# A change to a kernel

A Trainium2 kernel in raw Bass. Each change is traced through the code before it is run; then its result is given, and at the end why.

## The inputs

From the reference program:

~~~python
D_MODEL = 1024
BATCH = 1
SEQ = 512
DEPTH = 1
PLE_DIM = 256
SGU_WIDTH = D_MODEL
SGU_CHUNK = 128
SGU_GROUPS = 8
SGU_GROUP_WIDTH = SGU_WIDTH // SGU_GROUPS
V_DIM = 128
MLA_HEADS = D_MODEL // V_DIM
QK_NOPE = 128
QK_ROPE = 64
QK_DIM = QK_NOPE + QK_ROPE
Q_LORA = 384
KV_LORA = 256
ROPE_THETA = 10000.0
Q_BLOCK = 128
N_EXPERTS = 64
N_GROUPS = 8
EXPERTS_PER_GROUP = N_EXPERTS // N_GROUPS
TOPK_GROUPS = 4
TOP_K = 8
EXPERT_FF = 256
SHARED_FF = 256
ROUTED_SCALE = 2.5
NORM_EPS = 1e-6
LN_EPS = 1e-5
NEG_INF = -1e30
kernel_name = 'hybrid_sgu_mla_moe_block'
_drawn_inputs = setup_inputs
def setup_inputs(seed: int = 0) -> dict:
    key = jax.random.key(seed)
    ks = iter(jax.random.split(key, 48))
    f32 = jnp.float32
    L = DEPTH
    def nrm(shape, fan_in):
        return jax.random.normal(next(ks), shape, f32) * (fan_in ** -0.5)
    def gain(shape):
        return 1.0 + 0.05 * jax.random.normal(next(ks), shape, f32)
    def small(shape, s):
        return s * jax.random.normal(next(ks), shape, f32)
    in_width = sum(_in_sizes())
    x = jax.random.normal(next(ks), (BATCH, SEQ, D_MODEL), f32)
    p = jax.random.normal(next(ks), (L, BATCH, SEQ, PLE_DIM), f32)
    offsets = jax.random.randint(next(ks), (BATCH, 1), 0, 4096, dtype=jnp.int32)
    positions = offsets + jnp.arange(SEQ, dtype=jnp.int32)[None, :]
    return {
        'x': x,
        'p': p,
        'positions': positions,
        'g_mix': gain((L, D_MODEL)),
        'w_in': nrm((L, D_MODEL, in_width), D_MODEL),
        'sgu_ln_g': gain((L, SGU_WIDTH)),
        'sgu_ln_b': small((L, SGU_WIDTH), 0.02),
        'sgu_w': nrm((L, SGU_GROUPS, SGU_CHUNK, SGU_CHUNK), SGU_CHUNK),
        'sgu_b': small((L, SGU_GROUPS, SGU_CHUNK), 0.02),
        'mla_g_qa': gain((L, Q_LORA)),
        'mla_w_qb': nrm((L, Q_LORA, MLA_HEADS * QK_DIM), Q_LORA),
        'mla_g_kva': gain((L, KV_LORA)),
        'mla_w_kvb': nrm((L, KV_LORA, MLA_HEADS * (QK_NOPE + V_DIM)), KV_LORA),
        'qk_g_q_nope': gain((L, QK_NOPE)),
        'qk_g_k_nope': gain((L, QK_NOPE)),
        'qk_g_q_rope': gain((L, QK_ROPE)),
        'qk_g_k_rope': gain((L, QK_ROPE)),
        'w_o': nrm((L, D_MODEL, D_MODEL), D_MODEL),
        'g_ffn': gain((L, D_MODEL)),
        'w_router': nrm((L, D_MODEL, N_EXPERTS), D_MODEL),
        'b_router': small((L, N_EXPERTS), 0.01),
        'w_exp_gate': nrm((L, N_EXPERTS, D_MODEL, EXPERT_FF), D_MODEL),
        'w_exp_up': nrm((L, N_EXPERTS, D_MODEL, EXPERT_FF), D_MODEL),
        'w_exp_down': nrm((L, N_EXPERTS, EXPERT_FF, D_MODEL), EXPERT_FF),
        'w_sh_gate': nrm((L, D_MODEL, SHARED_FF), D_MODEL),
        'w_sh_up': nrm((L, D_MODEL, SHARED_FF), D_MODEL),
        'w_sh_down': nrm((L, SHARED_FF, D_MODEL), SHARED_FF),
        'g_ple_in': gain((L, D_MODEL)),
        'w_ple_gate': nrm((L, D_MODEL, D_MODEL), D_MODEL),
        'w_ple_proj': nrm((L, PLE_DIM, D_MODEL), PLE_DIM),
        'g_ple_out': gain((L, D_MODEL)),
    }
def setup_inputs(seed=0):
    import zlib
    import numpy as np
    out = dict(_drawn_inputs(seed))
    spreads = {}
    factors = {'qk_g_q_rope': 2.764, 'g_ple_in': 8.0, 'g_ple_out': 2.88}
    for name, (base, spread) in spreads.items():
        noise = np.random.default_rng([zlib.crc32(name.encode()), seed]).standard_normal(out[name].shape)
        drawn = base * np.exp(spread * noise) if base else spread * noise
        out[name] = jnp.asarray(drawn.astype(out[name].dtype))
    for name, factor in factors.items():
        out[name] = (out[name] * factor).astype(out[name].dtype)
    return out
~~~

## The kernel

This version passes the check below. Parts that the changes do not touch are left out, as marked.

~~~python
import concourse.bass as bass
from concourse import mybir
from contextlib import ExitStack
import numpy as np
def hybrid_block_kernel(nc, a, out):
    F32, F32R, BF16 = mybir.dt.float32, mybir.dt.float32r, mybir.dt.bfloat16
    I32, U32 = mybir.dt.int32, mybir.dt.uint32
    ALU, ACT, AX = mybir.AluOpType, mybir.ActivationFunctionType, mybir.AxisListType
    P = 128
    SEQ, D = a["x"].shape[1], a["x"].shape[2]
    NT, KD = SEQ // P, D // P
    PLE = a["p"].shape[3]
    G = a["sgu_w"].shape[1]
# ... lines 14 to 17 left out
    E = a["w_router"].shape[2]
    FF = a["w_exp_gate"].shape[3]
    NG, TOPG, TOPK = 8, 4, 8
# ... lines 21 to 28 left out
    RING = 4
    WGU, WDN = KD * 2 * FF, KF * D
    WEXP = WGU + WDN
    NS = 104
    NPASS_MAX = -(-SEQ // NS)
    Q_LOOP = (E - 8) // RING
    h2_dram = nc.dram_tensor("h2_rows", (SEQ, D), F32, kind="Internal").ap()
    pn_dram = nc.dram_tensor("ple_rows", (SEQ, D), F32, kind="Internal").ap()
    y_dram = nc.dram_tensor("expert_rows", (SEQ * TOPK, D), F32, kind="Internal").ap()
    ctx = ExitStack()
    with ctx:
        def sb(name, width, dt=F32):
            return ctx.enter_context(nc.sbuf_tensor(name, [P, width], dt))
# ... lines 42 to 46 left out
        def sem(name):
            return ctx.enter_context(nc.semaphore(name))
        def v2(t, at, x, y):
            return t[:, at:at + x * y].rearrange("p (x y) -> p x y", x=x)
# ... lines 51 to 54 left out
        hT_, hT_r_ = sb2("hT", KD * SEQ)
        hT = v2(hT_, 0, KD, SEQ)
        V = v3(hT_, 0, NT, H, VD)
        hT_hi = v2(hT_r_, 0, KD, SEQ)
        win, win_r = sb2("win", 2 * 4096)
        ya_ = sb("ya", NT * D)
        ya = v2(ya_, 0, NT, D)
        xg = [ya_[:, i * D:(i + 1) * D] for i in range(2)]
        yo = [ya_[:, (2 + i) * D:(3 + i) * D] for i in range(2)]
        arena, arena_r = sb2("arena", RING * WEXP)
        base = 0
# ... lines 66 to 98 left out
        otmp = [arena[:, o_otmp + i * P:o_otmp + (i + 1) * P] for i in range(2)]
        lng, lnb = arena[:, o_sq:o_sq + D], arena[:, o_sq + D:o_sq + 2 * D]
        kpeT = arena[:, o_kpeT:o_kpeT + SEQ]
        tabq = [v2(arena, o_tab + i * NT * HR, NT, HR) for i in range(4)]
        tabk = [v2(arena, o_tab + (4 + i) * NT * HR, NT, HR) for i in range(4)]
        wpj = v2(arena, 0, PLE // P, D)
        pT = v2(arena, PLE // P * D, PLE // P, SEQ)
        o_psq = PLE // P * (D + SEQ)
        mT = [[v2(arena_r, WEXP + (2 * part + i) * D, KD, P) for i in range(2)] for part in range(2)]
        z2 = 2 * WEXP
        gffn, gpo = arena[:, z2:z2 + D], arena[:, z2 + D:z2 + 2 * D]
        h2s = [arena[:, z2 + (2 + i) * D:z2 + (3 + i) * D] for i in range(4)]
        wgu = [arena[:, r * WEXP:r * WEXP + WGU].rearrange("p (g k f) -> p k g f", g=2, k=KD)
# ... lines 112 to 118 stand in the diff
        S_all = work[:, 0:SEQ].bitcast(BF16)
        S_ = [S_all[:, i * SEQ:(i + 1) * SEQ].rearrange("p (t q) -> p t q", t=NT)
              for i in range(2)]
# ... lines 122 to 128 left out
        kprot = v3(work, 512, NT, 2, ROPE)
        ang = [v2(work, D + i * P, NT, HR) for i in range(6)]
        h3 = [work[:, i * D:(i + 1) * D] for i in range(2)]
# ... lines 132 to 138 stand in the diff
        rank = v2(rank_, 0, E, NT)
        wr = sb("wr", KD * E)
        brt = sb("brt", E)
        sm = sb("small", 208)
        smi = sb("smalli", 8, I32)
        NSMALL = 4
        gidx = [sb(f"gidx{i}", 1, U32) for i in range(4)]
        sidx = [sb(f"sidx{i}", 1, U32) for i in range(2)]
        slots = [sm[:, 180 + 3 * i:183 + 3 * i] for i in range(4)]
        wt = [z[:, 2:3] for z in slots]
        rows = sb("rows", P)
# ... lines 150 to 156 left out
        posf, gmix, gple, bsp = col["positions"], col["g_mix"], col["g_ple_in"], col["sgu_b"]
# ... lines 158 to 160 left out
        addc = sm[:, 36:38]
# ... lines 162 to 168 left out
        nb_i = smi[0:1, 6:7]
# ... lines 170 to 181 left out
        MT = work[0:E, 0:SEQ]
# ... lines 183 to 185 left out
        bank = [ctx.enter_context(nc.psum_tensor(f"bank{i}", [P, 512], F32)) for i in range(8)]
# ... lines 187 to 190 left out
        win_ready = [sem(f"win_ready{i}") for i in range(2)]
# ... lines 192 to 194 left out
        tr_done, tr_free = sem("tr_done"), [sem(f"tr_free{i}") for i in range(2)]
# ... lines 196 to 208 left out
        h2_n, h2_st, pn_st = sem("h2_n"), sem("h2_stored"), sem("pn_stored")
        rt_logit, rt_score, m_ready = sem("rt_logit"), sem("rt_score"), sem("m_ready")
        rk_done, ks_done, rank_ready, R_ready, nb_ready = sem("rk_done"), sem("ks_done"), sem("rank_ready"), sem("R_ready"), sem("nb_ready")
        sh_gu, sh_silu, sh_a, sh_at, sh_aT, sh_dn, sh_y = (sem(f"sh_{n}") for n in ("gu", "silu", "a", "at", "aT", "dn", "y"))
        held = sem("held")
# ... lines 214 to 216 left out
        sel_ready, tab_done, tab_sum, idx_ready = sem("sel_ready"), sem("tab_done"), sem("tab_sum"), sem("idx_ready")
        gath = [sem(f"gathered{i}") for i in range(2)]
        scat = [sem(f"scattered{i}") for i in range(2)]
# ... lines 220 to 228 stand in the diff
        T_M = T_K + H
        T_H2 = T_M + 2 * NT
        T_P = T_H2 + 2 * (NT - 1)
        T_MT = T_P + PLE // P + 2
        T_H3 = T_MT + 2
        assert T_H3 % 2 == 0 and T_H2 % 2 == 0
        P_SGU, P_Q, P_KV, P_WO, P_PLE = 40, 48, 64, 80, 88
        W_Q, W_KV, W_WO, W_SHDN, W_SHGU, W_GATE = 10, 14, 18, 20, 21, 22
        def chunk_width(w):
            return (QL, KVL + ROPE)[w] if w < 2 else 512
        def win_at(w):
            return (w % 2) * 4096
# ... lines 241 to 248 left out
        def win_count(w):
            return 16 * (w // 2 + 1) + (16 if w % 2 and w >= W_SHGU else 0)
        def T_h2(t):
            return T_H2 + 2 * t if t < NT - 1 else T_P + PLE // P
        def step_T(s):
            return T_Q + 3 * (s + 1) if s < 4 else T_K + 2 * (s - 3)
# ... lines 255 to 260 stand in the diff
        block = ctx.enter_context(nc.Block())
        @block.sync
        def _(sp):
            for t in range(NT):
                sp.dma_start(x[:, t, :], a["x"][0, t * P:(t + 1) * P, :]).then_inc(ld_x[t], 16)
            def free(w):
                if w < W_SHDN:
                    sp.wait_ge(pj_done, last_P(w))
                else:
                    sp.wait_ge(sh_gu if w == W_SHGU else sh_dn, NT)
            def chunk(w, dst, src):
                if w >= 2:
                    free(w - 2)
                sp.dma_start(dst, src).then_inc(win_ready[w % 2], 16)
# ... lines 275 to 300 left out
            sp.wait_ge(ya_add, NA)
            sp.wait_ge(kp_rot, 1)
            sp.dma_start(gffn, bc(a["g_ffn"][0], D)).then_inc(ld_late, 16)
            sp.dma_start(gpo, bc(a["g_ple_out"][0], D)).then_inc(ld_late, 16)
            sp.dma_start(pbuf, a["p"][0, 0].rearrange("(t q) n -> q t n", q=P)).then_inc(ld_p, 16)
            sp.dma_start(wpj, a["w_ple_proj"][0].rearrange("(k p) n -> p k n", p=P)).then_inc(ld_pj, 16)
            free(W_SHGU - 2)
            for g, name in enumerate(("w_sh_gate", "w_sh_up")):
                at0 = win_at(W_SHGU) + g * KD * FF
                sp.dma_start(win[:, at0:at0 + KD * FF],
                             a[name][0].rearrange("(p k) f -> p (k f)", p=P)).then_inc(win_ready[1], 16)
# ... lines 312 to 314 left out
            for i in range(4):
                sp.wait_ge(pj_free[i], P_PLE // 4 + 2)
            expert(0, 0)
            expert(3, 3)
            sp.wait_ge(h2_st, 16 * NT)
            sp.wait_ge(tr_done, T_MT)
            sp.wait_ge(ple_n, NT)
# ... lines 322 to 325 left out
            with sp.Fori(1, E // RING) as q:
                for r in range(RING):
                    sp.wait_ge(dn_done, q * RING + (r - RING + 1))
                    expert(q * RING + r, r, one=False)
            sp.wait_ge(nb_ready, 1)
            n_pass = sp.value_load(nb_i, min_val=1, max_val=NPASS_MAX)
            with sp.If(n_pass > 1):
                with sp.Fori(1, n_pass) as b:
                    with sp.Fori(0, E // RING) as q:
                        for r in range(RING):
                            sp.wait_ge(dn_done, b * E + q * RING + (r - RING + 1))
                            expert(q * RING + r, r, one=False)
# ... lines 338 to 353 stand in the diff
            def link(ins):
                steps[0] += 1
                ins.then_inc(pool_step, 1)
                pool.wait_ge(pool_step, steps[0])
# ... lines 358 to 360 left out
            pool.memset(tri[:, :], 1.0)
            link(pool.memset(ones[:, :], 1.0))
            for m in (ident, identb):
                pool.affine_select(out=m[:, :], in_=m[:, :], compare_op=ALU.not_equal, fill=1.0, base=0,
                                   pattern=[[-1, P]], channel_multiplier=1)
            pool.affine_select(out=negmask[:, :], in_=negmask[:, :], compare_op=ALU.is_ge, fill=-BIG, base=0,
                               pattern=[[-1, P]], channel_multiplier=1)
            pool.affine_select(out=tri[:, :], in_=tri[:, :], compare_op=ALU.is_ge, fill=0.0, base=-1,
                               pattern=[[1, P]], channel_multiplier=-1).then_inc(const_pool, 1)
# ... lines 370 to 374 left out
            pool.affine_select(out=wsp, in_=wsp, compare_op=ALU.is_ge, fill=0.0, base=0,
                               pattern=[[0, G], [-1, P]], channel_multiplier=1).then_inc(wsp_m, 1)
            pool.wait_ge(ld_small, 16 * NSMALL)
            link(pool.tensor_scalar(gqr[:, :], gqr[:, :], SCALE, None, ALU.mult))
            pool.wait_ge(sincos, 2)
            for tab, g in ((tabq, gqr), (tabk, gkr)):
                for i, (trig, half) in enumerate(((ang[4], 0), (ang[5], 1), (ang[4], 1), (ang[5], 0))):
                    gain = g[:, half * HR:(half + 1) * HR].unsqueeze(1).broadcast_to([P, NT, HR])
                    last = pool.tensor_tensor(tab[i], trig, gain, ALU.mult)
            link(last)
            pool.memset(addc[:, 0:1], 4096.0)
            pool.memset(addc[:, 1:2], float(4096 * TOPK))
            pool.iota(pcol, pattern=[[0, 1]], base=0, channel_multiplier=1,
# ... lines 388 to 394 stand in the diff
                    return z.unsqueeze(2).broadcast_to([P, NT, 2, HR]) if len(z.shape) == 3 else z
                t1, t2 = rt
                for d, s1, s2, i1, i2, op in ((dst1, src1, src2, 0, 1, ALU.subtract),
                                              (dst2, src2, src1, 2, 3, ALU.add)):
                    pool.tensor_tensor(t1, full(s1), full(tab[i1]), ALU.mult)
                    link(pool.tensor_tensor(t2, full(s2), full(tab[i2]), ALU.mult))
                    last = pool.tensor_tensor(d, t1, t2, op)
                    if d is dst1:
# ... lines 403 to 409 left out
            for t in range(NT):
                pool.wait_ge(ln_x, t + 1)
                link(pool.tensor_tensor(vbuf[:, t, :], vbuf[:, t, :], lng, ALU.mult))
                pool.tensor_tensor(vbuf[:, t, :], vbuf[:, t, :], lnb, ALU.add).then_inc(ln_v, 1)
            for c in range(4):
# ... lines 415 to 417 left out
                else:
                    pool.wait_ge(tr_done, step_T(c - 1))
# ... lines 420 to 424 left out
            for n in range(NA):
# ... lines 426 to 428 left out
                pool.tensor_tensor(dst, dst, otmp[n % 2], ALU.add).then_inc(ya_add, 1)
                (c, k), low_part = divmod(n // 2, KD), n % 2
                if n == 0:
                    pool.wait_ge(tr_done, T_K)
                if k == 0 and not low_part:
                    pool.wait_ge(win_ready[c], win_count(W_WO + c))
                w_ = v2(win, win_at(c), KD, 512)[:, k, :]
                if not low_part:
                    pool.tensor_copy(wo_hi[c][k], w_).then_inc(wo_hi_r, 1)
                else:
                    pool.wait_ge(wo_hi_r, n // 2 + 1)
                    pool.tensor_tensor(v2(win_r, win_at(c), KD, 512)[:, k, :], w_, wo_hi[c][k].bitcast(F32),
                                       ALU.subtract).then_inc(wo_lo_r, 1)
            for t in range(NT):
                pool.wait_ge(ple_n, t + 1)
                pool.dma_start(pn_dram[t * P:(t + 1) * P, :], ya[:, t, :]).then_inc(pn_st, 16)
            pool.wait_ge(pn_st, 16 * NT)
# ... lines 446 to 462 stand in the diff
                pool.sem_inc(held, 1)
                pool.indirect_dma_start(y_dram, bass.IndirectOffsetOnAxis(sidx[j % 2][0:NS, 0:1], 0),
                                        yo[j % 2][0:NS], None,
                                        bounds_check=last_row, oob_is_err=False).then_inc(scat[j % 2], 16)
            def step(b, q, j):
                if q is not None or 1 <= j <= E:
# ... lines 469 to 476 stand in the diff
                        step(b, q, j)
                for j in range(E - 3, E + 1):
# ... lines 479 to 488 stand in the diff
                act.dma_start(dst, src).then_inc(ld_small, 16)
            act.dma_start(pos_i, a["positions"][0].rearrange("(t p) -> t p", p=P)).then_inc(ld_pos, 16)
# ... lines 491 to 502 left out
            def hT_evac(t):
                for T in (T_H + 2 * t, T_H + 2 * t + 1):
                    act.wait_ge(tr_done, T + 1)
                    act.activation(hT_hi[:, 4 * (T % 2):4 * (T % 2) + 4, t * P:(t + 1) * P],
                                   bank[4 + T % 2][:, :].rearrange("p (k q) -> p k q", k=4), ACT.Copy).then_inc(hT_hi_ready, 1)
            def split(w):
                n = chunk_width(w)
                act.wait_ge(win_ready[w % 2], win_count(w))
                for k in range(KD):
                    if w >= 1:
                        act.wait_ge(whi_used, KD * (w - 1) + k + 1)
                    act.activation(whi_r[:, k, 0:n], v2(win, win_at(w), KD, n)[:, k, :], ACT.Copy,
                                   scale=gmix[:, k:k + 1]).then_inc(hi_ready, 1)
# ... lines 516 to 528 left out
            def evac(w, t):
                act.wait_ge(pj_done, 4 * w + t + 1)
                b_ = bank[t]
# ... lines 532 to 542 left out
                elif w < 4:
                    act.activation(vbuf[:, t, half], b_[:, :], ACT.Gelu_apprx_tanh).then_inc(pj_free[t], 1)
                elif w < 6:
                    act.activation(ya[:, t, half], b_[:, :], ACT.Gelu_apprx_tanh).then_inc(pj_free[t], 1)
# ... lines 547 to 564 left out
            for i in range(2):
                T = T_WSP + i
# ... lines 567 to 569 left out
            for k in range(KQ + KKV + 1):
                T = T_LAT + k
# ... lines 572 to 577 left out
            for s in range(9):
                if s < 8:
                    for t in range(NT):
# ... lines 581 to 589 left out
                        b_ = bank[n % 4]
# ... lines 591 to 600 left out
                if 1 <= s <= 4:
                    c = s - 1
                    for h in range(2):
                        T = T_Q + 3 * c + h
# ... lines 605 to 626 left out
            def mT_evac(t):
                for half in range(2):
                    T = T_M + 2 * t + half
# ... lines 630 to 644 left out
            def ple_evac(n):
                t, half = divmod(n, 2)
                act.wait_ge(pj_done, P_PLE + n + 1)
                b_ = bank[(P_PLE + n) % 4]
# ... lines 649 to 658 left out
            for k in range(PLE // P):
                T = T_P + k
                act.wait_ge(tr_done, T + 1)
                act.activation(pT[:, k, :], bank[4 + T % 2][:, :], ACT.Copy).then_inc(tr_free[T % 2], 1)
# ... lines 663 to 671 left out
            for m in range(NT + 1):
# ... lines 673 to 680 left out
                if m >= 1:
# ... lines 682 to 684 left out
                    act.activation(aT[(m - 1) % 2], bank[4][:, 0:FF].rearrange("p (k q) -> p k q", k=KF),
                                   ACT.Copy).then_inc(sh_aT, 1)
            act.wait_ge(pn_st, 16 * NT)
            act.wait_ge(nb_ready, 1)
            n_pass = act.value_load(nb_i, min_val=1, max_val=NPASS_MAX)
            def step(b, q, j):
# ... lines 691 to 696 left out
                if not free or 1 <= j <= E:
# ... lines 698 to 701 left out
                    act.activation(aT[n % 2], bank[4][:, 0:FF].rearrange("p (k q) -> p k q", k=KF),
                                   ACT.Copy).then_inc(at_ready, 1)
                if not free or 0 <= j + 1 < E:
                    act.wait_ge(xt_done, at(b, q, 1, j + 2))
                    act.activation(xgT[:, 0:4, :], bank[0][:, :].rearrange("p (k q) -> p k q", k=4),
                                   ACT.Copy).then_inc(xta, 1)
                if not free or 1 <= j <= E:
# ... lines 709 to 712 left out
                    act.activation(yo[n % 2][:, 0:512], bank[6][:, :], ACT.Copy).then_inc(yA, 1)
            with act.Fori(0, n_pass) as b:
# ... lines 715 to 717 left out
                    for j in range(5, 5 + RING):
                        step(b, q, j)
                for j in range(E - 3, E + 1):
# ... lines 721 to 726 stand in the diff
                    if t >= 1:
                        act.wait_ge(g_x, 2 * (t - 1) + half + 1)
                    act.activation(gt[:, half * 512:(half + 1) * 512], bank[2 * (t % 2) + half][:, :],
                                   ACT.Sigmoid).then_inc(g_sig, 1)
            for t in range(NT):
                act.wait_ge(yt_red, t + 1)
                if t >= 2:
                    act.wait_ge(tr_done, T_H3 + 2 * (t - 1))
# ... lines 735 to 740 stand in the diff
        @block.vector
        def _(dve):
            steps = [0]
            def link(ins):
                steps[0] += 1
                ins.then_inc(dve_step, 1)
                dve.wait_ge(dve_step, steps[0])
            def mean(dst, src, n, eps):
                return dve.tensor_scalar(dst, src, 1.0 / n, eps, ALU.mult, ALU.add)
            def rep(z, shape, axis):
                return z.unsqueeze(axis).broadcast_to(shape)
            def half_T(T):
                return bank[4 + T % 2][:, :].rearrange("p (k q) -> p k q", k=4)
# ... lines 754 to 759 left out
            def h_evac(t):
                for half in range(2):
                    T = T_H + 2 * t + half
# ... lines 763 to 768 left out
                    last.then_inc(tr_free[T % 2], 1)
            def split(w):
                n = chunk_width(w)
                for k in range(KD):
                    dve.wait_ge(hi_ready, KD * w + k + 1)
                    dve.scalar_tensor_tensor(v2(win_r, win_at(w), KD, n)[:, k, :], v2(win, win_at(w), KD, n)[:, k, :],
                                             gmix[:, k:k + 1], whi_r[:, k, 0:n].bitcast(F32), ALU.mult, ALU.subtract).then_inc(lo_ready, 1)
            for t in range(NT):
# ... lines 777 to 780 left out
                dve.tensor_scalar(hst[t], x[:, t, :], st[3][:, t:t + 1], None, ALU.mult).then_inc(rms_x, 1)
# ... lines 782 to 840 left out
            for s in range(9):
# ... lines 842 to 850 left out
                if 1 <= s <= 4:
                    T = T_Q + 3 * (s - 1) + 2
                    dve.wait_ge(tr_done, T + 1)
                    dve.tensor_copy(qrT[:, s - 1, :], bank[4 + T % 2][:, :]).then_inc(tr_free[T % 2], 1)
                elif s >= 5:
                    for h in range(2):
                        T = T_K + 2 * (s - 5) + h
# ... lines 858 to 885 left out
            def mT_low(t):
                for half in range(2):
                    T = T_M + 2 * t + half
                    dve.wait_ge(mT_hi, 2 * t + half + 1)
                    ks = slice(4 * half, 4 * half + 4)
# ... lines 891 to 916 left out
            def sh_hidden(m):
                dve.wait_ge(sh_silu, m + 1)
                if m >= 2:
                    dve.wait_ge(sh_at, m - 1)
                hidden(m, None).then_inc(sh_a, 1)
# ... lines 922 to 965 left out
            for i in range(3):
                part = Rv[:, :, :, 6 + i].rearrange("p e t -> p t e")
# ... lines 968 to 976 left out
            for t in range(NT):
                dve.scalar_tensor_tensor(ya[:, t, :], ya[:, t, :], st[7][:, t:t + 1], gpo,
                                         ALU.mult, ALU.mult).then_inc(ple_n, 1)
# ... lines 980 to 992 left out
            for i in range(2):
                T = T_MT + i
                dve.wait_ge(tr_done, T + 1)
                dve.tensor_copy(MT[:, i * 256:(i + 1) * 256], bank[4 + T % 2][0:E, 0:256]).then_inc(tr_free[T % 2], 1)
            sh_hidden(2)
# ... lines 998 to 1000 left out
            link(dve.scalar_tensor_tensor(rank, pr, 1.0, Mv, ALU.add, ALU.mult))
            dve.tensor_scalar(rank_[:, :], rank_[:, :], -1.0, None, ALU.add).then_inc(rank_ready, 1)
            link(dve.tensor_reduce(cmp_[:, 0:1], bank[0][:, NT * E:NT * E + E], AX.X, ALU.max))
            for i in range(1, NPASS_MAX):
                last = dve.tensor_scalar(cmp_[:, i:i + 1], cmp_[:, 0:1], float(NS * i), None, ALU.is_gt)
            link(last)
# ... lines 1007 to 1029 stand in the diff
                    select(b, q, j + 3)
                if not free or 0 <= j < E:
                    dve.wait_ge(silu_done, at(b, q, 1, j + 1))
                    if not free or j >= 2:
                        dve.wait_ge(at_done, at(b, q, 1, j - 1))
                    dve.wait_ge(idx_ready, at(b, q, 1, j + 1))
# ... lines 1036 to 1039 left out
                if not free or 1 <= j <= E:
# ... lines 1041 to 1044 left out
                    dve.tensor_tensor(sidx[n % 2][:, :], slots[n % 4][:, 1:2], addc[:, 1:2], ALU.add)
                    dve.tensor_copy(yo[n % 2][:, 512:1024], bank[7][:, :]).then_inc(yB, 1)
                if not free or j + 3 < E:
                    n = j + 3
# ... lines 1049 to 1060 stand in the diff
                        step(b, q, j)
                for j in range(E - 3, E + 1):
# ... lines 1063 to 1082 stand in the diff
                link(dve.reciprocal(st[3][:, t:t + 1], st[2][:, t:t + 1]))
# ... lines 1084 to 1092 stand in the diff
        @block.tensor
        def _(pe):
            def transposes(T, srcs, rows=P):
                if T >= 2:
                    pe.wait_ge(tr_free[T % 2], T // 2)
                for i, src in enumerate(srcs):
                    last = pe.transpose(bank[4 + T % 2][0:rows, i * P:(i + 1) * P], src, ident[:, :])
                last.then_inc(tr_done, 1)
# ... lines 1101 to 1108 left out
            def tok(t):
                return slice(t * P, (t + 1) * P)
# ... lines 1111 to 1117 left out
            def z_chunk(slot, width, free, before):
                lo = v2(win_r, win_at(slot), KD, width)
                for t in range(NT):
                    if free is None:
                        for i in range(2):
                            pe.wait_ge(tr_free[i], t + 1)
                    else:
                        pe.wait_ge(pj_free[t], free)
                    for k in range(KD):
# ... lines 1127 to 1130 left out
                        w_hi, w_lo = whi_r[:, k, 0:width], lo[:, k, :]
                        b_ = bank[t][:, 0:width]
# ... lines 1133 to 1182 left out
            for s in range(NA + 2):
                if s < NA:
# ... lines 1185 to 1188 left out
                    b_ = bank[s % 2]
# ... lines 1190 to 1221 left out
            def logits(t):
                for i in range(2):
                    pe.wait_ge(tr_free[i], T_h2(t) // 2 + 1)
# ... lines 1225 to 1231 left out
            for t in range(NT):
                for i in range(2):
                    pe.wait_ge(tr_free[i], T_M // 2 + t + 1)
                for c in range(2):
# ... lines 1236 to 1238 left out
                    for k in range(KD):
                        hi, lo = mT[0][t % 2][:, k, :], mT[1][t % 2][:, k, :]
# ... lines 1241 to 1252 left out
            for i in range(2):
                pe.wait_ge(tr_free[i], T_P // 2 + 1)
# ... lines 1255 to 1265 left out
            pe.wait_ge(win_ready[1], win_count(W_SHGU))
            shgu = win[:, win_at(1):win_at(1) + WGU].rearrange("p (g k f) -> p k g f", g=2, k=KD)
            shdn = v2(win, win_at(0), KF, D)
# ... lines 1269 to 1276 left out
            def down(aT_buf, w):
                for half in range(2):
                    for k in range(KF):
# ... lines 1280 to 1286 stand in the diff
                    gate_up(bank[2 + m % 2], hT[:, :, tok(m)], shgu).then_inc(sh_gu, 1)
                if m == 2:
                    pe.wait_ge(m_ready, 1)
                    pe.wait_ge(sh_aT, 1)
                    for i in range(2):
                        T = T_MT + i
                        for t in range(2):
                            last = pe.transpose(bank[4 + i][0:E, tok(t)], rt_M[:, 2 * i + t, :], ident[:, :])
                        last.then_inc(tr_done, 1)
                    for t in range(NT):
                        for u in range(t + 1):
                            pe.matmul(bank[0][:, t * E:(t + 1) * E], (ones if u < t else tri)[:, :], rt_M[:, u, :],
                                      start=(u == 0), stop=(u == t))
                    for t in range(NT):
                        last = pe.matmul(bank[0][:, NT * E:NT * E + E], ones[:, :], rt_M[:, t, :],
# ... lines 1302 to 1311 stand in the diff
                    if n >= 1:
                        pe.wait_ge(sh_aT, n)
                        for i in range(2):
                            pe.wait_ge(tr_free[i], T_H3 // 2)
                    hidden_T(a_[n % 2]).then_inc(sh_at, 1)
                if m >= 2:
                    n = m - 2
                    pe.wait_ge(sh_aT, n + 1)
                    if n == 0:
                        pe.wait_ge(win_ready[0], win_count(W_SHDN))
                        pe.wait_ge(rt_score, 1)
# ... lines 1323 to 1329 stand in the diff
                free = q is None
                if not free or 0 <= j < E:
                    pe.wait_ge(w_gu[j % RING], at(b, q, 8, 32 * (j // RING + 1)))
# ... lines 1333 to 1343 left out
                if not free or j + 3 < E:
                    n = j + 3
                    pe.wait_ge(sel_ready, at(b, q, 1, n + 1))
                    if not free or n >= 1:
                        pe.wait_ge(idx_ready, at(b, q, 1, n))
                    for t in range(NT):
                        r_ = Rv[:, n, t, :] if free else Rv[:, bass.ds(q * RING + n, 1), t, :].rearrange("p o c -> p (o c)")
                        last = pe.matmul(bank[5][:, 0:9], S_[n % 2][:, t, :], r_, start=(t == 0), stop=(t == NT - 1))
                    last.then_inc(tab_done, 1)
                if not free or 0 <= j + 1 < E:
                    n = j + 1
                    pe.wait_ge(gath[n % 2], at(b, q, 8, 16 * (n // 2 + 1)))
# ... lines 1356 to 1358 left out
                    for k in range(KD):
                        last = pe.transpose(bank[k // 4][:, (k % 4) * P:(k % 4 + 1) * P], xg[n % 2][:, k * P:(k + 1) * P],
                                            ident[:, :])
                    last.then_inc(xt_done, 1)
                if not free or 1 <= j <= E:
                    n = j - 1
                    pe.wait_ge(at_ready, at(b, q, 1, n + 1))
                    pe.wait_ge(w_dn[n % RING], at(b, q, 4, 16 * (n // RING + 1)))
                    if not free or n >= 1:
                        pe.wait_ge(yA, at(b, q, 1, n))
# ... lines 1369 to 1375 stand in the diff
                        step(b, q, j)
                for j in range(E - 3, E + 1):
# ... lines 1378 to 1383 stand in the diff
                    transposes(T_H3 + 2 * t + half, blocks(h3[t % 2], half))
            h3_T(0)
            for t in range(NT):
                for i in range(2):
# ... lines 1388 to 1400 stand in the diff
_INS = ["x", "p", "positions", "g_mix", "w_in", "sgu_ln_g", "sgu_ln_b", "sgu_w", "sgu_b", "mla_g_qa", "mla_w_qb",
        "mla_g_kva", "mla_w_kvb", "qk_g_q_nope", "qk_g_k_nope", "qk_g_q_rope", "qk_g_k_rope", "w_o", "g_ffn",
        "w_router", "b_router", "w_exp_gate", "w_exp_up", "w_exp_down", "w_sh_gate", "w_sh_up", "w_sh_down",
# ... lines 1404 to 1417 left out
~~~

## The check

Each version is built for the chip and then run in the instruction-level simulator with its race detector on. The run must end, and the outputs must be finite and agree with the reference within bounds. A version can fail by a data race, a semaphore race, a deadlock, NaN or inf, wrong values, a read of memory that it has not written, or a refusal by the build. The simulator fills memory that was never written with NaN and refuses most reads of bytes that still belong to an earlier tile. The race detector takes semaphore waits and drains, with what follows from them, as order. Queue order serves between TensorE's matmuls and transposes, except in the row-tile case below; on another engine it does not order a compute instruction's write after an earlier compute instruction's read, whatever the distance. It also counts as data races, when nothing orders them, two engines on one PSUM bank and 32-partition quadrant, reads included; two matmuls from different row tiles of one tiling mode into one bank and quadrant; and two Pool instructions in which different Q7 cores both read or both write the same 16 partitions, the cores being counted from each operand's start partition. A wait on an engine's compute instruction covers its earlier compute instructions. Most reads of SBUF or PSUM bytes last written under another tensor's name are refused, padding included.

## Change 1, to the kernel above

~~~diff
--- before.py
+++ after.py
@@ -112,7 +112,9 @@
                for r in range(RING)]
         wdn = [v2(arena, r * WEXP + WGU, KF, D) for r in range(RING)]
         YT = TOPK * D
-        yt = [arena[:, (t % 3) * YT:(t % 3 + 1) * YT] for t in range(NT)]
+        yt = [arena[:, (t % 2) * YT:(t % 2 + 1) * YT] for t in range(NT)]
+        g_hi = [v2(arena_r, 2 * YT + c * 4096, KD, 512) for c in range(2)]
+        h3T = [[v2(hT_r_, (2 * part + i) * D, KD, P) for i in range(2)] for part in range(2)]
         work, work_r = sb2("work", 3328)
         wo_at = [(arena_r, 3 * WEXP + i * 512) for i in range(WEXP // 512)] + [(work_r, D + i * 512) for i in range(4)]
         wo_hi = [[t_[:, o:o + 512] for t_, o in wo_at[c * KD:(c + 1) * KD]] for c in range(2)]
@@ -132,7 +134,7 @@
         gt = work[:, 2 * D:3 * D]
         ident, tri, ones = sb("ident", P), sb("tri", P), sb("ones", P)
         identb, negmask = sb("identb", P, BF16), sb("negmask", P, BF16)
-        iota = sb("iota", (NPASS_MAX - 1) * NS + P)
+        iota = sb("iota", NPASS_MAX * NS + P)
         R = sb("R", E * NT * 9, BF16)
         Rv = R[:, :].rearrange("p (e t c) -> p e t c", e=E, t=NT)
         rank_ = sb("rank", E * NT)
@@ -220,9 +222,10 @@
         xt_done, xta, xtb = sem("xt_done"), sem("xt_evac_a"), sem("xt_evac_b")
         gu_done, silu_done, a_ready, at_done, at_ready = sem("gu_done"), sem("silu_done"), sem("a_ready"), sem("at_done"), sem("at_ready")
         dn_done, yA, yB = sem("dn_done"), sem("y_evac_a"), sem("y_evac_b")
-        yt_ld = [sem(f"yt_loaded{t}") for t in range(NT)]
+        yt_ld = [sem(f"yt_loaded{n}") for n in range(2 * NT)]
         pn_ld, yt_add, yt_red = sem("pn_loaded"), sem("yt_add"), sem("yt_red")
         f_sq, f_ms, f_rt, f_h3 = sem("f_sq"), sem("f_ms"), sem("f_rt"), sem("f_h3")
+        g_hi_r, g_lo_r, h3_hi = sem("gate_hi_ready"), sem("gate_lo_ready"), sem("h3_hi_ready")
         g_done, g_sig, g_x, out_st = sem("g_done"), sem("g_sig"), sem("g_x"), sem("out_stored")
         T_H, T_WSP, T_LAT, T_KPE, T_Q = 0, 2 * NT, 2 * NT + 2, 2 * NT + 2 + KQ + KKV, 2 * NT + 3 + KQ + KKV
         T_K = T_Q + 3 * (H // 2)
@@ -255,6 +258,8 @@
         def at(b, q, per_expert, c):
             val = b * int(E * per_expert) + c if b is not None else c
             return val if q is None else q * int(RING * per_expert) + val
+        def ahead(b, c):
+            return c if b is None else b * E + (E + c)
         w_in = a["w_in"][0]
         def bc(row, n):
             return row.rearrange("(o n) -> o n", o=1).broadcast_to([P, n])
@@ -338,16 +343,22 @@
             for i in range(2):
                 sp.wait_ge(scat[i], n_pass * (16 * E // 2))
             for t in range(NT):
-                if t == 3:
-                    sp.wait_ge(yt_red, 1)
-                sp.dma_start(yt[t], y_dram[t * P * TOPK:(t + 1) * P * TOPK, :]
-                             .rearrange("(q s) n -> q (s n)", q=P)).then_inc(yt_ld[t], 16)
+                if t >= 2:
+                    sp.wait_ge(yt_red, t - 1)
+                rows_of_tile = y_dram[t * P * TOPK:(t + 1) * P * TOPK, :].rearrange("(q s) n -> q (s n)", q=P)
+                for i in range(2):
+                    half = slice(i * YT // 2, (i + 1) * YT // 2)
+                    sp.dma_start(yt[t][:, half], rows_of_tile[:, half]).then_inc(yt_ld[2 * t + i], 16)
                 if t == 0:
+                    for i in range(2):
+                        sp.wait_ge(gath[i], n_pass * (16 * E // 2) + 16)
                     sp.dma_start(ya, pn_dram.rearrange("(t q) n -> q t n", q=P)).then_inc(pn_ld, 16)
             for t in range(NT):
-                sp.wait_ge(g_x, 2 * (t + 1))
-                sp.dma_start(out[0, t * P:(t + 1) * P, :], x[:, t, :]).then_inc(out_st, 16)
-            sp.wait_ge(out_st, 16 * NT)
+                for i in range(2):
+                    sl = slice(i * 512, (i + 1) * 512)
+                    sp.wait_ge(g_x, 2 * t + i + 1)
+                    sp.dma_start(out[0, t * P:(t + 1) * P, sl], x[:, t, sl]).then_inc(out_st, 16)
+            sp.wait_ge(out_st, 32 * NT)
         @block.gpsimd
         def _(pool):
             steps = [0]
@@ -388,7 +399,7 @@
                       allow_small_or_imprecise_dtypes=True)
             pool.iota(addt, pattern=[[P, NT]], base=-4096, channel_multiplier=0,
                       allow_small_or_imprecise_dtypes=True)
-            pool.iota(iota[:, :], pattern=[[1, (NPASS_MAX - 1) * NS + P]], base=0, channel_multiplier=0,
+            pool.iota(iota[:, :], pattern=[[1, NPASS_MAX * NS + P]], base=0, channel_multiplier=0,
                       allow_small_or_imprecise_dtypes=True).then_inc(const_pool, 1)
             def rotate(src1, src2, tab, dst1, dst2, dup):
                 def full(z):
@@ -446,17 +457,22 @@
             pool.memset(ya_[:, 0:2 * D], 0.0).then_inc(xg_zero, 1)
             pool.wait_ge(h2_st, 16 * NT)
             pool.wait_ge(nb_ready, 1)
-            n_pass = pool.value_load(nb_i, min_val=1, max_val=NPASS_MAX)
             pool.wait_ge(xg_zero, 1)
             last_token, last_row = pool.to_reg(SEQ - 1), pool.to_reg(SEQ * TOPK - 1)
+            def gather_rows(j):
+                pool.sem_inc(held, 1)
+                pool.indirect_dma_start(xg[j % 2][0:NS], None, h2_dram,
+                                        bass.IndirectOffsetOnAxis(gidx[j % 4][0:NS, 0:1], 0),
+                                        bounds_check=last_token, oob_is_err=False).then_inc(gath[j % 2], 16)
+            def first_gathers(b):
+                for j in range(2):
+                    pool.wait_ge(idx_ready, ahead(b, j + 1))
+                    gather_rows(j)
             def gather(b, q, j):
                 pool.wait_ge(idx_ready, at(b, q, 1, j + 1))
                 if q is not None or j >= 2:
                     pool.wait_ge(xt_done, at(b, q, 1, j - 1))
-                pool.sem_inc(held, 1)
-                pool.indirect_dma_start(xg[j % 2][0:NS], None, h2_dram,
-                                        bass.IndirectOffsetOnAxis(gidx[j % 4][0:NS, 0:1], 0),
-                                        bounds_check=last_token, oob_is_err=False).then_inc(gath[j % 2], 16)
+                gather_rows(j)
             def scatter(b, q, j):
                 pool.wait_ge(yA, at(b, q, 1, j + 1))
                 pool.wait_ge(yB, at(b, q, 1, j + 1))
@@ -469,8 +485,10 @@
                     scatter(b, q, j - 1)
                 if q is not None or j + 3 < E:
                     gather(b, q, j + 3)
+            first_gathers(None)
+            n_pass = pool.value_load(nb_i, min_val=1, max_val=NPASS_MAX)
             with pool.Fori(0, n_pass) as b:
-                for j in range(-3, 5):
+                for j in range(-1, 5):
                     step(b, None, j)
                 with pool.Fori(0, Q_LOOP) as q:
                     for j in range(5, 5 + RING):
@@ -479,10 +497,13 @@
                     step(b, None, j)
                 for i in range(2):
                     pool.wait_ge(scat[i], at(b, None, 8, 16 * E // 2))
-            for t in range(NT):
-                pool.wait_ge(yt_ld[t], 16)
+                first_gathers(b)
+            for t in range(NT):
                 z = yt[t]
-                pool.tensor_tensor(z[:, 6 * D:7 * D], z[:, 6 * D:7 * D], z[:, 7 * D:8 * D], ALU.add).then_inc(yt_add, 1)
+                for i in range(2):
+                    pool.wait_ge(yt_ld[2 * t + i], 16)
+                    at0 = (4 * i + 2) * D
+                    pool.tensor_tensor(z[:, at0:at0 + D], z[:, at0:at0 + D], z[:, at0 + D:at0 + 2 * D], ALU.add).then_inc(yt_add, 1)
         @block.scalar
         def _(act):
             def small(dst, src):
@@ -721,6 +742,11 @@
                     step(b, None, j)
                 for i in range(2):
                     act.wait_ge(scat[i], at(b, None, 8, 16 * E // 2))
+            for c in range(2):
+                act.wait_ge(win_ready[c], win_count(W_GATE + c))
+                for k in range(KD):
+                    act.activation(g_hi[c][:, k, :], v2(win, win_at(c), KD, 512)[:, k, :], ACT.Copy,
+                                   scale=gple[:, k:k + 1]).then_inc(g_hi_r, 1)
             def gate(t):
                 for half in range(2):
                     act.wait_ge(g_done, 2 * t + half + 1)
@@ -735,6 +761,13 @@
                 act.activation(h3[t % 2], x[:, t, :], ACT.Square, accum_out=st[0][:, t:t + 1]).then_inc(f_sq, 1)
                 act.wait_ge(f_ms, t + 1)
                 act.activation(st[2][:, t:t + 1], st[1][:, t:t + 1], ACT.Sqrt).then_inc(f_rt, 1)
+                for half in range(2):
+                    T = T_H3 + 2 * t + half
+                    act.wait_ge(tr_done, T + 1)
+                    if t >= 2:
+                        act.wait_ge(g_done, 2 * (t - 1))
+                    act.activation(h3T[0][t % 2][:, 4 * half:4 * half + 4, :],
+                                   bank[4 + T % 2][:, :].rearrange("p (k q) -> p k q", k=4), ACT.Copy).then_inc(h3_hi, 1)
                 if t >= 1:
                     gate(t - 1)
             gate(NT - 1)
@@ -1007,23 +1040,38 @@
             link(dve.tensor_reduce(cmp_[:, 0:1], cmp_[:, 1:NPASS_MAX], AX.X, ALU.add))
             dve.tensor_scalar(nb_i, cmp_[0:1, 0:1], 1.0, None, ALU.add).then_inc(nb_ready, 1)
             sh_out(0)
-            sh_hidden(3)
             dve.wait_ge(ks_done, 1)
             dve.tensor_copy(Rv[:, :, :, 5], bank[1][:, 0:NT * E].rearrange("p (t e) -> p e t", t=NT)).then_inc(R_ready, 1)
+            def one_hot(j, ranks, slot_numbers):
+                dve.tensor_tensor(S_[j % 2], rep(ranks, [P, NT, P], 2),
+                                  iota[:, slot_numbers].unsqueeze(1).broadcast_to([P, NT, P]),
+                                  ALU.is_equal).then_inc(sel_ready, 1)
+            def tokens_of(n, count):
+                dve.tensor_reduce(slots[n % 4], bank[5][:, 0:9].rearrange("p (c i) -> p c i", c=3),
+                                  AX.X, ALU.add).then_inc(tab_sum, 1)
+                dve.wait_ge(tab_sum, count)
+                dve.tensor_tensor(gidx[n % 4][:, :], slots[n % 4][:, 0:1], addc[:, 0:1], ALU.add).then_inc(idx_ready, 1)
+            def first_selects(b):
+                for j in range(2):
+                    one_hot(j, rank[:, j, :], slice(0, P) if b is None else bass.ds(b * NS + NS, P))
+            def first_tokens(b):
+                for j in range(2):
+                    dve.wait_ge(tab_done, ahead(b, j + 1))
+                    tokens_of(j, ahead(b, j + 1))
+            dve.wait_ge(rank_ready, 1)
+            first_selects(None)
+            sh_hidden(3)
+            first_tokens(None)
             for m in range(1, NT):
                 sh_out(m)
             dve.wait_ge(nb_ready, 1)
-            dve.wait_ge(rank_ready, 1)
-            dve.wait_ge(pn_st, 16 * NT)
             n_pass = dve.value_load(nb_i, min_val=1, max_val=NPASS_MAX)
             def select(b, q, j):
                 if q is not None or j >= 2:
                     dve.wait_ge(tab_done, at(b, q, 1, j - 1))
                 e = j if q is None else q * RING + j
                 r_ = rank[:, e, :] if q is None else rank[:, bass.ds(e, 1), :].rearrange("p o t -> p (o t)")
-                dve.tensor_tensor(S_[j % 2], rep(r_, [P, NT, P], 2),
-                                  iota[:, bass.ds(b * NS, P)].unsqueeze(1).broadcast_to([P, NT, P]),
-                                  ALU.is_equal).then_inc(sel_ready, 1)
+                one_hot(j, r_, bass.ds(b * NS, P))
             def step(b, q, j):
                 free = q is None
                 if not free or j + 3 < E:
@@ -1049,12 +1097,9 @@
                     dve.wait_ge(tab_done, at(b, q, 1, n + 1))
                     if not free or n >= 4:
                         dve.wait_ge(yB, at(b, q, 1, n - 3))
-                    dve.tensor_reduce(slots[n % 4], bank[5][:, 0:9].rearrange("p (c i) -> p c i", c=3),
-                                      AX.X, ALU.add).then_inc(tab_sum, 1)
-                    dve.wait_ge(tab_sum, at(b, q, 1, n + 1))
-                    dve.tensor_tensor(gidx[n % 4][:, :], slots[n % 4][:, 0:1], addc[:, 0:1], ALU.add).then_inc(idx_ready, 1)
+                    tokens_of(n, at(b, q, 1, n + 1))
             with dve.Fori(0, n_pass) as b:
-                for j in range(-3, 5):
+                for j in range(-1, 5):
                     step(b, None, j)
                 with dve.Fori(0, Q_LOOP) as q:
                     for j in range(5, 5 + RING):
@@ -1063,20 +1108,30 @@
                     step(b, None, j)
                 for i in range(2):
                     dve.wait_ge(scat[i], at(b, None, 8, 16 * E // 2))
+                first_selects(b)
+                first_tokens(b)
             def gated(t):
                 for half in range(2):
                     dve.wait_ge(g_sig, 2 * t + half + 1)
                     sl = slice(half * 512, (half + 1) * 512)
                     link(dve.tensor_tensor(gt[:, sl], gt[:, sl], ya[:, t, sl], ALU.mult))
                     dve.tensor_tensor(x[:, t, sl], x[:, t, sl], gt[:, sl], ALU.add).then_inc(g_x, 1)
-            dve.wait_ge(pn_ld, 16)
-            for t in range(NT):
-                dve.wait_ge(yt_ld[t], 16)
-                dve.wait_ge(yt_add, t + 1)
+            for n in range(2 * KD):
+                c, k = divmod(n, KD)
+                dve.wait_ge(g_hi_r, n + 1)
+                dve.scalar_tensor_tensor(v2(win_r, win_at(c), KD, 512)[:, k, :], v2(win, win_at(c), KD, 512)[:, k, :],
+                                         gple[:, k:k + 1], g_hi[c][:, k, :].bitcast(F32), ALU.mult, ALU.subtract).then_inc(g_lo_r, 1)
+            for t in range(NT):
                 z = yt[t]
-                for i in range(1, 7):
-                    link(dve.tensor_tensor(x[:, t, :], x[:, t, :], z[:, i * D:(i + 1) * D], ALU.add))
-                dve.tensor_tensor(x[:, t, :], x[:, t, :], z[:, 0:D], ALU.add).then_inc(yt_red, 1)
+                for i in range(2):
+                    dve.wait_ge(yt_ld[2 * t + i], 16)
+                    for n in range(4 * i, 4 * i + 3):
+                        if n == 4 * i + 2:
+                            dve.wait_ge(yt_add, 2 * t + i + 1)
+                        last = dve.tensor_tensor(x[:, t, :], x[:, t, :], z[:, n * D:(n + 1) * D], ALU.add)
+                        if n < 6:
+                            link(last)
+                last.then_inc(yt_red, 1)
                 dve.wait_ge(f_sq, t + 1)
                 mean(st[1][:, t:t + 1], st[0][:, t:t + 1], D, EPS).then_inc(f_ms, 1)
                 dve.wait_ge(f_rt, t + 1)
@@ -1084,9 +1139,12 @@
                 dve.tensor_scalar(h3[t % 2], x[:, t, :], st[3][:, t:t + 1], None, ALU.mult).then_inc(f_h3, 1)
                 for half in range(2):
                     T = T_H3 + 2 * t + half
-                    dve.wait_ge(tr_done, T + 1)
-                    dve.tensor_tensor(hT[:, 4 * half:4 * half + 4, t * P:(t + 1) * P], half_T(T),
-                                      rep(gple[:, 4 * half:4 * half + 4], [P, 4, P], 2), ALU.mult).then_inc(tr_free[T % 2], 1)
+                    dve.wait_ge(h3_hi, 2 * t + half + 1)
+                    ks = slice(4 * half, 4 * half + 4)
+                    dve.tensor_tensor(h3T[1][t % 2][:, ks, :], half_T(T), h3T[0][t % 2][:, ks, :].bitcast(F32),
+                                      ALU.subtract).then_inc(tr_free[T % 2], 1)
+                if t == 1:
+                    dve.wait_ge(pn_ld, 16)
                 if t >= 1:
                     gated(t - 1)
             gated(NT - 1)
@@ -1280,7 +1338,23 @@
                         last = pe.matmul(bank[6 + half][:, :], aT_buf[:, k, :], w[:, k, half * 512:(half + 1) * 512],
                                          start=(k == 0), stop=(k == KF - 1))
                 return last
+            def tab(b, j):
+                if b is None and j == 0:
+                    pe.wait_ge(R_ready, 1)
+                else:
+                    pe.wait_ge(idx_ready, ahead(b, j))
+                pe.wait_ge(sel_ready, ahead(b, j + 1))
+                for t in range(NT):
+                    last = pe.matmul(bank[5][:, 0:9], S_[j % 2][:, t, :], Rv[:, j, t, :], start=(t == 0), stop=(t == NT - 1))
+                last.then_inc(tab_done, 1)
             for m in range(NT + 2):
+                if m == 3:
+                    for i in range(2):
+                        pe.wait_ge(tr_free[i], T_H3 // 2)
+                    for t in range(NT):
+                        last = pe.matmul(bank[1][:, t * E:(t + 1) * E], MT[:, tok(t)], tri[0:E, 0:E],
+                                         start=True, stop=True)
+                    last.then_inc(ks_done, 1)
                 if m < NT:
                     if m >= 2:
                         pe.wait_ge(sh_a, m - 1)
@@ -1302,10 +1376,7 @@
                                          start=(t == 0), stop=(t == NT - 1))
                     last.then_inc(rk_done, 1)
                 if m == 3:
-                    for t in range(NT):
-                        last = pe.matmul(bank[1][:, t * E:(t + 1) * E], MT[:, tok(t)], tri[0:E, 0:E],
-                                         start=True, stop=True)
-                    last.then_inc(ks_done, 1)
+                    tab(None, 0)
                 if 1 <= m <= NT:
                     n = m - 1
                     pe.wait_ge(sh_a, n + 1)
@@ -1323,7 +1394,8 @@
                     else:
                         pe.wait_ge(sh_y, n)
                     down(aT[n % 2], shdn).then_inc(sh_dn, 1)
-            pe.wait_ge(R_ready, 1)
+                    if n == 1:
+                        tab(None, 1)
             pe.wait_ge(sh_y, NT)
             n_pass = pe.value_load(nb_i, min_val=1, max_val=NPASS_MAX)
             def step(b, q, j):
@@ -1369,7 +1441,7 @@
                         pe.wait_ge(yB, at(b, q, 1, n))
                     down(aT[n % 2], wdn[n % RING]).then_inc(dn_done, 1)
             with pe.Fori(0, n_pass) as b:
-                for j in range(-3, 5):
+                for j in range(-1, 5):
                     step(b, None, j)
                 with pe.Fori(0, Q_LOOP) as q:
                     for j in range(5, 5 + RING):
@@ -1378,6 +1450,8 @@
                     step(b, None, j)
                 for i in range(2):
                     pe.wait_ge(scat[i], at(b, None, 8, 16 * E // 2))
+                for j in range(2):
+                    tab(b, j)
             def h3_T(t):
                 pe.wait_ge(f_h3, t + 1)
                 for half in range(2):
@@ -1388,13 +1462,17 @@
                     pe.wait_ge(tr_free[i], T_H3 // 2 + t + 1)
                 for half in range(2):
                     w = W_GATE + half
-                    pe.wait_ge(win_ready[w % 2], win_count(w))
                     if t >= 2:
                         pe.wait_ge(g_sig, 2 * (t - 2) + half + 1)
-                    rhs = v2(win, win_at(w), KD, 512)
+                    w_lo = v2(win_r, win_at(w), KD, 512)
                     for k in range(KD):
-                        last = pe.matmul(bank[2 * (t % 2) + half][:, :], hT[:, k, tok(t)], rhs[:, k, :],
-                                         start=(k == 0), stop=(k == KD - 1))
+                        if t == 0:
+                            pe.wait_ge(g_lo_r, KD * half + k + 1)
+                        hi, lo = h3T[0][t % 2][:, k, :], h3T[1][t % 2][:, k, :]
+                        b_ = bank[2 * (t % 2) + half][:, :]
+                        pe.matmul(b_, hi, g_hi[half][:, k, :], start=(k == 0), stop=False)
+                        pe.matmul(b_, lo, g_hi[half][:, k, :], start=False, stop=False)
+                        last = pe.matmul(b_, hi, w_lo[:, k, :], start=False, stop=(k == KD - 1))
                     last.then_inc(g_done, 1)
                     if half == 0 and t + 1 < NT:
                         h3_T(t + 1)
~~~

### Trace

1. Hunks in order.
 - `yt` goes from 3 slots to 2. `g_hi` is new in `arena_r`, and `h3T` is new in `hT_r_`.
 - `iota` is 104 columns wider.
 - `yt_ld` becomes 8 semaphores. `g_hi_r`, `g_lo_r`, `h3_hi` and `ahead` are new.
 - sync: half-tile `yt` loads, a `gath` wait before the `ya` load, half-row output stores.
 - gpsimd: the first two gathers of a pass run ahead; the loop starts at j=-1; half-wise adds.
 - scalar: writes `g_hi` and `h3T[0]`.
 - vector: selects and tokens 0 and 1 run ahead; the `pn_st` wait is gone; low parts are computed; the reduction is by halves.
 - tensor: `tab` is new, `ks_done` moves ahead of gate_up(3), and the gate takes three matmuls.

2. Space. WGU = 4096, WDN = 2048, WEXP = 6144, so the arena has 24576 columns. `yt` spans 0..16384; `g_hi` ends at 16384+8192 = 24576, exactly the end. `h3T` takes 4*1024 = 4096 columns, all of `hT`. `iota` becomes 5*104+128 = 648 columns; the largest start is `b * NS + NS` = 520, and 520+128 = 648. SBUF growth is 416 bytes. Some tensors are unprinted, so no total can be formed.

3. Does moving `ks_done` lose order? It reads `MT`; `tr_free` at `T_H3 // 2` is waited on just above it, after the vector copies into `MT`. The skipped `sh_a >= 2` was already met at m=2, n=1 (`sh_a, n + 1`). Bank 1 gets no new neighbour.

4. `S_` shares work columns 0..512 with `MT`. Could first_selects overwrite `MT` while ks reads it? Vector runs `dve.wait_ge(ks_done, 1)` first, which closes it.

5. Prologue deadlock?
 - Vector: sh_out(0) needs sh_dn 1, given at m=2. Then ks_done (head of m=3), R_ready, sel_ready 1 and 2, sh_hidden(3), tab_done 1.
 - Tensor at m=3: ks, gate_up(3), then `tab(None, 0)` waiting for R_ready and sel_ready 1. Both come before vector's sh_hidden(3), so there is no cycle.
 - tab_done 2 needs down(1): hidden_T(2) needs sh_a 3 from sh_hidden(2), already past; `sh_y >= 1` comes from sh_out(0); then idx_ready 1 from token 0. Every supplier precedes its consumer.

6. Bank 5 in the prologue: its last content was the T_MT transpose, evacuated before the `tr_free` wait. tab(None,1) waits idx_ready 1, after vector read tab 0. Step n=2 waits idx_ready 2. The removed plain `R_ready` wait now sits in tab(None,0), ahead of xt's writes to banks 0 and 1; the rank reads of bank 0 precede sel_ready on vector.

7. Removed `dve.wait_ge(pn_st, 16 * NT)`: vector writes `yo` in `ya_` while the pn store may still read. The first such write follows expert 0's down, hence gath[0], which Pool issues after its own `pool.wait_ge(pn_st, 16 * NT)`. Ordered by that chain. For `iota` and `addc`, the constants precede Pool's wo_hi work, which feeds tensor and, through transposes, vector.

8. Counts across passes. In pass 0, ahead(None) gives 1 and 2, and step j=-1 takes n=2: sel_ready 3, tab_done 3, idx_ready 3. The last step gives 64; ahead(0,1) = 65 and ahead(0,2) = 66; pass 1 step j=-1 waits at(1,..,3) = 67. `gath[0]` per pass is 8*64 = 512, and the tail is +16. Sync waits n_pass*512+16 on both, so the extra gathers finish before the `ya` load overwrites `xg`.

9. Buffers at a pass end. S_[0], S_[1]: vector has waited tab_done 64 for its tokens. slots and gidx 0 and 1: vector waits both scat totals, which follow the yA and yB evacuations and the earlier gathers. xg: Pool waits scat too, and scatter 63 follows yA, dn_done and thus the transposes. tab(b,0) waits idx_ready b*64+64, so bank 5 is free. On the last pass no rank matches; a row then sums to zero, and adding 4096 exceeds last_token, so it is skipped with `oob_is_err=False`, just as empty slots are in ordinary passes.

10. After the loop, scalar's Square writes `h3[0]` over S_. It waits yt_red 1, given by vector after first_tokens, which waited for the last tab. h3_T(0) writes banks 4 and 5 after f_h3, later still. Both close.

11. `g_hi` lies over ring slots 2 and 3. Scalar's in-loop scat waits put all expert downs before it, and each loaded expert is consumed. Scalar waits win_ready 192 and 208; vector waits g_hi_r n+1 before writing low parts over win; tensor waits g_lo_r up to 16. All bytes have a writer first. Folding gain as `gple[:, k:k + 1]` into weight row (p,k) equals the former product on transposed h3.

12. h3T at t=0, 2 and 3: scalar reads bank 4+T%2 after tr_done, then h3_hi; vector reads the bank only after h3_hi, then tr_free. So scalar and vector never share a bank. Reuse at t=2 waits g_done 2, at t=3 g_done 4; vector's low part inherits this through h3_hi. Vector takes one PSUM input, which the Trainium skill permits (two would read zeros). All matmul operands are float32r views.

13. Pipeline cycle at t=1: scalar's h3_hi needs h3_T(1), issued after t=0 half 0; gate(0) needs g_done 1 and 2, independent of t=1. gated(0) needs g_sig 1 and 2, then t=2 proceeds. At t=3 tensor needs g_sig 3, from gate(1) during scalar's t=2, and g_done 3 and 4 are past. No cycle.

14. Reduction: Pool adds 3 into 2 and 7 into 6; vector adds 0,1,2,4,5,6, waiting yt_add 2t+1 and 2t+2. All eight rows count once. Steps n<6 are linked; n=6 signals yt_red, and f_sq brings it back before h3 reads x. Slot reuse at t=2 waits yt_red 1, which covers Pool's reads by way of yt_add. pn_ld is waited at t=1, before the first gated(0). Output: 8 stores of 16 = 128 = 32*NT, each after g_x 2t+i+1.

15. Pool's value_load after first_gathers still follows nb_ready, and the bound registers are set before it. The first gathers follow `h2_st` and the `xg_zero` wait. No printed line waits on `held`, and its increments stay one per gather and one per scatter.

16. Weighing: no step left an open fault. The riskiest access is the trailing speculative gather into `xg` beneath the `ya` reload, closed by `n_pass * (16 * E // 2) + 16`. The remaining doubts are the unprinted SBUF total and the lines left out. The forecast is that the version passes.

Verdict before the run: it passes the check (chance of passing: 84 in 100).

### Result

The version passed the check.

## Why change 1 passed

A near version failed with a semaphore race:

~~~text
SemaphoreRace: Pool (I-758) waits for semaphore $214 yt_loaded0 >= 16, which can be met by SP (I-263) (incremented it to 16) and also by SP (I-264) (incremented it to 32): on hardware the wait may pass after either.
~~~

From that version to this one:

~~~diff
--- before.py
+++ after.py
@@ -223,5 +223,5 @@
         gu_done, silu_done, a_ready, at_done, at_ready = sem("gu_done"), sem("silu_done"), sem("a_ready"), sem("at_done"), sem("at_ready")
         dn_done, yA, yB = sem("dn_done"), sem("y_evac_a"), sem("y_evac_b")
-        yt_ld = [sem(f"yt_loaded{t}") for t in range(NT)]
+        yt_ld = [sem(f"yt_loaded{n}") for n in range(2 * NT)]
         pn_ld, yt_add, yt_red = sem("pn_loaded"), sem("yt_add"), sem("yt_red")
         f_sq, f_ms, f_rt, f_h3 = sem("f_sq"), sem("f_ms"), sem("f_rt"), sem("f_h3")
@@ -349,5 +349,5 @@
                 for i in range(2):
                     half = slice(i * YT // 2, (i + 1) * YT // 2)
-                    sp.dma_start(yt[t][:, half], rows_of_tile[:, half]).then_inc(yt_ld[t], 16)
+                    sp.dma_start(yt[t][:, half], rows_of_tile[:, half]).then_inc(yt_ld[2 * t + i], 16)
                 if t == 0:
                     for i in range(2):
@@ -502,5 +502,5 @@
                 z = yt[t]
                 for i in range(2):
-                    pool.wait_ge(yt_ld[t], 16 * (i + 1))
+                    pool.wait_ge(yt_ld[2 * t + i], 16)
                     at0 = (4 * i + 2) * D
                     pool.tensor_tensor(z[:, at0:at0 + D], z[:, at0:at0 + D], z[:, at0 + D:at0 + 2 * D], ALU.add).then_inc(yt_add, 1)
@@ -1125,5 +1125,5 @@
                 z = yt[t]
                 for i in range(2):
-                    dve.wait_ge(yt_ld[t], 16 * (i + 1))
+                    dve.wait_ge(yt_ld[2 * t + i], 16)
                     for n in range(4 * i, 4 * i + 3):
                         if n == 4 * i + 2:
~~~

The reduction can break most easily where it starts on the first half of a `yt` tile while the second half is still loading. Sync issues both loads back to back, with no wait between them. Each reports to its own semaphore, `.then_inc(yt_ld[2 * t + i], 16)`, declared as `range(2 * NT)`. Pool and Vector wait `yt_ld[2 * t + i], 16`, which only that half's load can meet.

The near version sent both halves to `yt_ld[t]` and waited `16 * (i + 1)`. Its message names Pool (I-758) waiting `yt_loaded0 >= 16`, which SP (I-263) or SP (I-264) could meet. The `>= 32` wait for the second half needs both loads, and the message does not name it. Vector's first-half wait had the same form; the message names only Pool's.

The deciding rule stands in the message and also in the Trainium skill's DMA page. A DMA adds its 16 as up to 16 engines finish separately, so with two loads in flight on one semaphore, 16 can be reached before the first has landed. That page reports stale reads on trn2 from such sharing and asks for one semaphore per in-flight slot. A chip run of the near version: not run.

The trace in hindsight. The forecast was right. Step 13 is false in part: it calls `g_done` 2 independent of t=1, but tensor issues half 1 of t=0 after `h3_T(1)`, which waits `f_h3` 2. There is still no cycle, since neither vector nor scalar waits `g_done` on the way to `f_h3` 2. The numbers recount: 520+128 = 648, 512+16 for `gath`, `win_ready` 192 and 208, 8 stores of 16 = 128.

The real risk was only touched. Step 1 noted that `yt_ld` "becomes 8 semaphores", and step 14 checked `yt_add`, `yt_red` and `pn_ld`. No step asked whether the two half loads could meet one another's wait, and the riskiest access named was the trailing gather.

Step 7's constants chain, step 9's table sums, step 12's float32r views and step 15's `held` rest partly on left-out lines. The pass settles these, and the SBUF total, for the build and simulator only.

To carry over. When one DMA load is split so that work can start on the first part, check that each part still in flight has its own completion semaphore, since a partial count on a shared one does not say which part landed.
